# A change to a kernel

A Trainium2 kernel in raw Bass. Each change is traced through the code before it is run; then its result is given, and at the end why.

## The inputs

From the reference program:

~~~python
D_MODEL = 1024
BATCH = 1
SEQ = 1024
DEPTH = 2
DEC_BATCH = 8
DEC_SEQ = 8
PAST_LEN = 8192
PAGE_SIZE = 128
N_AB_LAYERS = (DEPTH + 1) // 2
N_CD_LAYERS = DEPTH // 2
D_A = D_MODEL // 2
CONV_A = 3
N_HEADS_B = 8
NOPE_DIM = 64
ROPE_DIM = 32
V_DIM = 64
Q_RANK = 384
KV_RANK = 256
ROPE_THETA = 10000.0
Q_BLOCK = 128
D_C = D_MODEL // 2
CONV_C = 31
D_D = D_MODEL // 2
G_D = 8
CHUNK = 128
D_FF = ((8 * D_MODEL // 3 + 255) // 256) * 256
D_IN_AB = 3 * D_A + Q_RANK + KV_RANK + ROPE_DIM
D_MIX_AB = D_A + N_HEADS_B * V_DIM
D_IN_CD = 2 * D_C + 2 * D_D
D_MIX_CD = D_C + D_D
EPS = 1e-6
NEG_INF = -1e30
SCALE_B = (NOPE_DIM + ROPE_DIM) ** -0.5
kernel_name = 'hybrid_shortconv_mla_conformer_gmlp_step'
~~~

The reference program's inputs, by name, type and shape:

~~~text
x_prompt: float32 [1, 1024, 1024]
x_sample: float32 [8, 8, 1024]
cache_ckv: float32 [1, 640, 128, 256]
cache_kpe: float32 [1, 640, 128, 32]
state_conv_a: float32 [1, 8, 2, 512]
state_conv_c: float32 [1, 8, 30, 512]
page_table: int32 [8, 64]
c_prompt: float32 [1, 1024]
c_sample: float32 [8, 1024]
w_mod: float32 [2, 1024, 6144]
b_mod: float32 [2, 6144]
norm_mix_pre: float32 [2, 1024]
norm_mix_post: float32 [2, 1024]
norm_ffn_pre: float32 [2, 1024]
norm_ffn_post: float32 [2, 1024]
w_in_ab: float32 [1, 1024, 2208]
conv_a_w: float32 [1, 3, 512]
q_norm: float32 [1, 384]
w_q_up: float32 [1, 384, 768]
kv_norm: float32 [1, 256]
w_kv_up: float32 [1, 256, 1024]
w_out_ab: float32 [1, 1024, 1024]
w_in_cd: float32 [1, 1024, 2048]
conv_c_w: float32 [1, 31, 512]
conv_c_b: float32 [1, 512]
ln_c_g: float32 [1, 512]
ln_c_b: float32 [1, 512]
ln_v_g: float32 [1, 512]
ln_v_b: float32 [1, 512]
w_spatial: float32 [1, 8, 128, 128]
b_spatial: float32 [1, 8, 128]
w_out_cd: float32 [1, 1024, 1024]
w_ffn_gate: float32 [2, 1024, 2816]
w_ffn_up: float32 [2, 1024, 2816]
w_ffn_down: float32 [2, 2816, 1024]
~~~

## The kernel

This version passes the check below. Parts that the changes do not touch are left out, as marked.

~~~python
from contextlib import ExitStack
import numpy as np
import concourse.bass as bass
from concourse import mybir
ALU = mybir.AluOpType
ACT = mybir.ActivationFunctionType
AX = mybir.AxisListType
F32 = mybir.dt.float32
F32R = mybir.dt.float32r
I32 = mybir.dt.int32
ds = bass.ds
P = 128
D = 1024
KD = D // P
NPR = 1024
NB, NT = 8, 8
NSA = NB * NT
T = NPR + NSA
# ... lines 19 to 21 left out
NH, NOPE, ROPE, VD = 8, 64, 32, 64
QR, KR = 384, 256
QH = NOPE + ROPE
# ... lines 25 to 34 left out
SCALE = float(QH) ** -0.5
NEG = -1e30
G4 = 4
NPAIR = NB // 2
HALF_PAGE = PAGE // 2
NG = HALF_PAGE // G4
NQK = 4
# ... lines 42 to 47 left out
M_SHM, M_SCM, M_GM, M_SHF, M_SCF, M_GF = 0, 8, 16, 24, 32, 40
NM = 48
class Link:
    def __init__(self, eng, sem, base=0):
        self.eng, self.sem, self.base, self.n = eng, sem, base, 0
    def __call__(self, ins):
        self.n += 1
        ins.then_inc(self.sem, 1)
        self.eng.wait_ge(self.sem, self.base + self.n)
# ... lines 57 to 63 left out
        self.cache_ckv = a["cache_ckv"]
        self.cache_kpe = a["cache_kpe"]
# ... lines 66 to 81 left out
        self.w_kv_up = a["w_kv_up"]
        self.w_out_ab = a["w_out_ab"]
# ... lines 84 to 110 left out
    def __init__(self, nc):
        super().__init__()
        self.owned = []
        self.callback(self.clear, nc)
# ... lines 115 to 117 left out
def sems(nc, cm, *names):
    made = [nc.alloc_semaphore(f"{n}_{nc.next_id()}") for n in names]
    cm.owned += made
    return made
def tile(nc, cm, name, shape, dt=F32, side="left"):
    return cm.enter_context(nc.sbuf_tensor(f"{name}_{nc.next_id()}", shape, dt, side=side))
# ... lines 124 to 127 left out
        ins = pe.matmul(c.ps[32 * q:32 * q + 32, bank, 0:Q], c.ones[:, 0:32], sq[:, q * Q:(q + 1) * Q],
                        start=start, stop=stop, skip_group_check=True)
# ... lines 130 to 132 left out
        ins = pe.matmul(c.ps[:, bank + q, 0:Q], c.first_rows[32 * q:32 * q + 32, :], packed[32 * q:32 * q + 32, :],
                        start=True, stop=True)
    return ins
class Stream:
    def __init__(self, c, cm, K, KM=P):
        nc = c.nc
        self.c, self.K = c, K
        self.raw = [tile(nc, cm, f"w_raw{u}", [P, K, KM]) for u in range(2)]
        self.w = [tile(nc, cm, f"w_split{u}", [P, 2, K, KM], F32R) for u in range(2)]
        self.loaded = sems(nc, cm, "w_loaded0", "w_loaded1")
        self.hi_done = sems(nc, cm, "w_hi0", "w_hi1")
        self.lo_done = sems(nc, cm, "w_lo0", "w_lo1")
        self.computed, self.emptied, self.passed = sems(nc, cm, "computed", "emptied", "passed")
    def set(self, u):
        return self.c.ps[:, 4 * u:4 * u + 4, 0:Q]
    def load(self, sp, u, turn, src, m=P):
# ... lines 149 to 151 left out
    def hi(self, act, u, turn, n, m=P):
# ... lines 153 to 155 left out
    def lo(self, pool, u, turn, m=P):
# ... lines 157 to 167 left out
    def products(self, pe, u, turn, n, HS, m=P):
# ... lines 169 to 171 left out
def three_pass(pe, ps, bank, w, HS, K, col, m, k0=0, k1=None):
# ... lines 173 to 182 left out
NSLOT, NRAW = 6, 2
# ... lines 184 to 213 left out
def stage_tail(c, HS, l, w_out, spill, nxt, out, ring, split, w_ahead):
    nc = c.nc
    Y = c.Y
# ... lines 217 to 221 left out
    with Stage(nc) as cm:
# ... lines 223 to 228 left out
        slots = [w[u][:, :, :] for u in range(NSLOT)]
# ... lines 230 to 247 left out
        sig_done, gated, hid_hi, hid_lo, y_set, f_squared, f_taken, turned, o_copied = sems(
            nc, cm, "sig_done", "gated", "hid_hi", "hid_lo", "y_set", "f_squared", "f_taken", "turned", "o_copied")
# ... lines 250 to 839 left out
        def _(dve):
# ... lines 841 to 883 left out
            def invert_x(p, q):
# ... lines 885 to 888 left out
                if q == 3:
                    layer, part, shift = nxt if p else (l, M_SCF, M_SHF)
                    step = Link(dve, s_step, 4 * p + 1)
# ... lines 892 to 1003 left out
            def step(i, fresh):
                gates(i, 0)
                for d in range(KD):
                    for q in range(4):
                        take(U.down(i, d, q), U.down(0, d, q), d, q, fresh)
                ups(i, 0)
                gates(i, 1)
                ups(i, 1)
# ... lines 1012 to 1107 left out
    for part, row, one in ((M_SCM, R_MIXPRE, True), (M_GM, R_MIXPOST, False), (M_SCF, R_FFNPRE, True),
                           (M_GF, R_FFNPOST, False)):
# ... lines 1110 to 1116 left out
MW = 512
NPANEL = 2 * 6 * D // MW
NFIRST = 4
CP = 32
KS = KA - 1
def panel_products(pe, c, bank, panel, k0, start, stop):
    for kk in range(4):
        ins = pe.matmul(c.ps[CP * kk:CP * kk + CP, bank, :], c.cpad[:, k0 + kk, :], panel[:, kk, :], start=start, stop=stop,
                        skip_group_check=True)
# ... lines 1126 to 1128 left out
def stage_begin(c, X, spill, x_spilled):
    nc = c.nc
    with Stage(nc) as cm:
# ... lines 1132 to 1139 left out
        XT = NPR // P
# ... lines 1141 to 1153 left out
        p_in = sems(nc, cm, *[f"panel_in{u}" for u in range(NFIRST)])
# ... lines 1155 to 1161 left out
        for r0, src in ((R_MIXPRE, c.norm_mix_pre), (R_MIXPOST, c.norm_mix_post),
                        (R_FFNPRE, c.norm_ffn_pre), (R_FFNPOST, c.norm_ffn_post),
                        (R_QN, c.q_norm), (R_KVN, c.kv_norm), (R_CB, c.conv_c_b),
                        (R_LG, c.ln_c_g), (R_LB, c.ln_c_b), (R_VG, c.ln_v_g), (R_VB, c.ln_v_b)):
# ... lines 1166 to 1208 left out
        def _(act):
            for v in range(4):
                src = c.x_prompt[0, v * 2 * P:(v + 1) * 2 * P, :].rearrange("(t p) d -> p t d", p=P)
# ... lines 1212 to 1215 left out
            for t in range(XT + 1):
# ... lines 1217 to 1220 left out
                src = x_nat[:, t, :] if t < XT else xs_nat[:, :]
# ... lines 1222 to 1243 left out
        def _(pe):
            pe.wait_ge(c_in, 48)
            for t in range(XT + 1):
# ... lines 1247 to 1250 left out
                for k in range(KD):
                    src = x_nat[:, t, k * P:(k + 1) * P] if t < XT else xs_nat[:, k * P:(k + 1) * P]
# ... lines 1253 to 1355 left out
def stage_front(c, HS, ya, cq, ckv, kq, tab, ctok, spill, x_spilled):
    nc = c.nc
    X = c.Y
# ... lines 1359 to 1363 left out
    NTL = NPR // P + 1
    units = [(t, q) for q in range(4) for t in range(NSL)] + [(t, q) for t in range(NSL, NFT) for q in range(4)]
    at = {u: n for n, u in enumerate(units)}
# ... lines 1367 to 1377 left out
    with Stage(nc) as cm:
# ... lines 1379 to 1417 left out
        def _(sp):
# ... lines 1419 to 1423 left out
            def load_panel(h):
# ... lines 1425 to 1428 left out
                src = c.w_mod[l].rearrange("(k p) n -> p k n", p=P)[:, 4 * (h % 2):4 * (h % 2) + 4, col:col + MW]
# ... lines 1430 to 1535 left out
        def _(act):
# ... lines 1537 to 1539 left out
            def high(q, k):
                n = Q if q < 3 else QP
                act.wait_ge(h_made, 8 * q + k + 1)
                t, bias, scale = hr[k % 4][:, 0:n], c.mod[:, M_SHM + k, 0:1], c.mod[:, M_SCM + k, 0:1]
# ... lines 1544 to 1620 left out
        def _(pool):
# ... lines 1622 to 1630 left out
            def add(n):
# ... lines 1632 to 1636 left out
                acc = ss[t == 4][:, qs(q)]
# ... lines 1638 to 1651 left out
        def _(dve):
# ... lines 1653 to 1672 left out
            def make_samples():
                step = Link(dve, s_step)
# ... lines 1675 to 1697 left out
            STEPS = 6
            def conv(j):
                step = Link(dve, conv_step, STEPS * j)
# ... lines 1701 to 1737 left out
            for n in range(N + 2):
# ... lines 1739 to 1748 left out
                if n in swap_at:
# ... lines 1750 to 1753 left out
                    dve.tensor_tensor(rs[64:96, qs(q)], c.ps[64:96, 5, 0:Q], tab[96:128, qs(q)], ALU.mult).then_inc(sin_set, 1)
# ... lines 1755 to 1768 left out
                if n < N and not by_act[n]:
                    empty(n)
            dve.wait_ge(p_set, NPL)
            scale_parts(dve, c, 0, (M_GM, M_SCF, M_GF))
# ... lines 1773 to 1786 stand in the diff
        q_sin = [work[:, u * T:(u + 1) * T] for u in range(2)]
        wq = work[:, 3 * NPR:3 * NPR + 3 * NH * P].rearrange("p (k h n) -> p k h n", k=3, h=NH)
        pr = [work[:, u * NPR:(u + 1) * NPR] for u in range(3)]
        pt = [work[:, (3 + u) * NPR:(4 + u) * NPR] for u in range(4)]
        wukT = [(tab, kq)[h // 4][0:NOPE, h % 4 * KR:(h % 4 + 1) * KR] for h in range(NH)]
        (kv_in, wq_in, swap_set, w_turned, w_copied, v_made, v_act, v_dve, k_made, k_act, k_dve, pe_set, q_made, q_act,
         q_sin_set, q_cos_set, q_roped, lat_made, lat_copied, qpe_set) = sems(
            nc, cm, "kv_in", "wq_in", "swap_set", "w_turned", "w_copied", "v_made", "v_act", "v_dve", "k_made", "k_act",
            "k_dve", "pe_set", "q_made", "q_act", "q_sin_set", "q_cos_set", "q_roped", "lat_made", "lat_copied", "qpe_set")
        (scored, masked, peaked, biased, exped, inverted, normed, turned, t_copied, valued, v_copied) = sems(
            nc, cm, "scored", "masked", "peaked", "biased", "exped", "inverted", "normed", "turned", "t_copied", "valued",
# ... lines 1798 to 1804 stand in the diff
            return u // 2 % NQ
        def pieces(u):
            n = (blk(u) + 1) * P
            return [(a, min(a + 512, n)) for a in range(0, n, 512)]
        first_piece = [0]
        for u in range(NU):
# ... lines 1811 to 1822 stand in the diff
            for h in range(NH):
                for k in range(2):
                    ins = pe.transpose(c.ps[0:NOPE, 4 + h // 2, (h % 2) * KR + k * P:(h % 2) * KR + (k + 1) * P],
                                       heads[:, k, h, 0:NOPE], c.ident)
# ... lines 1827 to 1858 left out
            def scores(u):
                h, b = head(u), blk(u)
                if u < 2:
                    pe.wait_ge(q_act, NH - 1)
                    pe.wait_ge(q_cos_set, NH - 1)
                else:
                    pe.wait_ge(exped, u - 1)
                if b == 0:
                    pe.wait_ge(q_roped, h + 1)
                    pe.wait_ge(pe_set, h + 1)
                for lo, hi in pieces(u):
                    ins = pe.matmul(sc[u % 2][:, lo:hi], qa[0:QH, h, b * P:(b + 1) * P], ka[0:QH, h, lo:hi],
                                    start=True, stop=True)
                ins.then_inc(scored, 1)
            def latents():
                pe.wait_ge(q_act, NH)
                pe.wait_ge(q_cos_set, NH)
# ... lines 1876 to 1880 left out
            def turn(u):
                pe.wait_ge(normed, u + 1)
                for j, (lo, hi) in enumerate(pieces(u)):
                    p = first_piece[u] + j
                    if p < 2:
                        pe.wait_ge(lat_copied, 2)
                    else:
                        pe.wait_ge(t_copied, p - 1)
# ... lines 1889 to 1899 stand in the diff
                        h = head(u)
                        ins = pe.matmul(c.ps[64 * e:64 * e + 64, 6 + m % 2, 0:P], va[:, k, h * VD:(h + 1) * VD],
                                        pt[u % 4][:, k * P:(k + 1) * P], start=(k == 0), stop=(k == b))
                ins.then_inc(valued, 1)
            scores(0)
            scores(1)
            latents()
# ... lines 1907 to 1912 stand in the diff
                    values((u - 2) // 2)
        @block.scalar
        def _(act):
            for t in range(0, NQ, 2):
                act.wait_ge(v_made, t + 1)
                act.activation(va[:, t, :], c.ps[:, t, :], ACT.Copy).then_inc(v_act, 1)
            for i in range(NH // 2):
                act.wait_ge(k_made, i + 1)
# ... lines 1921 to 1926 left out
            def exp(u):
                n = (blk(u) + 1) * P
                act.wait_ge(biased, u + 1)
                if u == 0:
                    act.wait_ge(q_roped, NH)
                if u >= 3:
                    act.wait_ge(turned, first_piece[u - 2])
                act.activation(pr[u % 3][:, 0:n], sc[u % 2][:, 0:n], ACT.Exp, bias=st[u % 4][:, 1:2], scale=SCALE,
                               accum_out=st[u % 4][:, 2:3]).then_inc(exped, 1)
            def copy_turned(u):
                if u >= 4:
                    act.wait_ge(valued, (u - 4) // 2 + 1)
                for j, (lo, hi) in enumerate(pieces(u)):
                    p = first_piece[u] + j
                    act.wait_ge(turned, p + 1)
                    act.activation(pt[u % 4][:, lo:hi], c.ps[:, 4 + p % 2, 0:hi - lo], ACT.Copy).then_inc(t_copied, 1)
            def copy_values(m):
                i, b = head(2 * m) // 2, blk(2 * m)
                act.wait_ge(valued, m + 1)
                act.activation(yb[:, i, b * P:(b + 1) * P], c.ps[:, 6 + m % 2, 0:P], ACT.Copy).then_inc(v_copied, 1)
            for u in range(NU + 3):
                if u < NU:
                    exp(u)
                if 2 <= u < NU + 2:
# ... lines 1951 to 1956 stand in the diff
            r = ROPE // 2
            for j in range(2):
                dve.tensor_copy(wq[:, :, :, QH + j * r:QH + (j + 1) * r],
                                wq[:, :, :, QH - (j + 1) * r:QH - j * r]).then_inc(swap_set, 1)
# ... lines 1961 to 1967 left out
            for i in range(NH // 2):
                dve.wait_ge(k_made, i + 1)
                dve.tensor_copy(ka[0:NOPE, 2 * i + 1, :].rearrange("p (a n) -> p a n", a=2),
                                c.ps[NOPE:P, 2 * i:2 * i + 2, :]).then_inc(k_dve, 1)
# ... lines 1972 to 1979 left out
            def maxes(u):
# ... lines 1981 to 1989 left out
                dve.tensor_reduce(s[:, 0:1], sc[u % 2][:, 0:n], AX.X, ALU.max).then_inc(peaked, 1)
                dve.wait_ge(peaked, u + 1)
                dve.tensor_scalar(s[:, 1:2], s[:, 0:1], -SCALE, None, ALU.mult).then_inc(biased, 1)
            def invert(u):
                s = st[u % 4]
                dve.wait_ge(exped, u + 1)
# ... lines 1996 to 1999 left out
            for k in range(2):
                dve.tensor_copy(qlat[:, k, :, :, :], c.ps[:, 4 + k, :].rearrange("p (h b t) -> p b h t", h=NH, b=NB)
                                ).then_inc(lat_copied, 1)
            for u in range(NU):
# ... lines 2004 to 2013 stand in the diff
                pool.tensor_tensor(qa[64:96, h, :], qa[64:96, h, :], q_sin[h % 2][64:96, :], ALU.add).then_inc(q_roped, 1)
            pool.wait_ge(q_roped, NH)
            for r in range(4):
                pool.tensor_copy(qpe[32 * r:32 * r + 32, :, :, :],
                                 qa[64:96, :, NPR:T].rearrange("p h (b t) -> p b h t", b=NB)).then_inc(qpe_set, 1)
                pool.wait_ge(qpe_set, r + 1)
            for u in range(NU):
                n = (blk(u) + 1) * P
# ... lines 2022 to 2028 stand in the diff
    H = G // 2
# ... lines 2030 to 2073 stand in the diff
                u, e = i % 2, slice(2 * i, 2 * i + 2)
# ... lines 2075 to 2115 stand in the diff
                i = h // NH_
                lo, hi = sorted((2 * h % 3, (2 * h + 1) % 3))
                pair = slice(lo, hi + 1, hi - lo)
                pe.wait_ge(q_in[i % 2], 272 * (i // 2) + 272)
                pe.wait_ge(turned, 2 * h + 2)
                pe.wait_ge(kturned, 2 * h + 2)
                if h >= 1:
                    pe.wait_ge(exped, h)
                for n in range(NCH + 1):
                    for a in range(4):
                        rows = slice(32 * a, 32 * a + 32)
                        for e in range(2):
                            keys = cT[rows, pair, e, :, 32 * n:32 * n + 32] if n < NCH else kT[rows, pair, e, :, :]
                            ins = pe.matmul(S_[64 * e:64 * e + 64, a, :].rearrange("p (s j i) -> p s j i", s=2, j=G4),
                                            q9[i % 2][rows, n, e, :], keys, start=(n == 0), stop=(n == NCH))
                ins.then_inc(scored, 1)
            def turn_p(h):
# ... lines 2133 to 2139 stand in the diff
                    ins = pe.transpose(PT_[:, j // G4, j % G4 * P:(j % G4 + 1) * P], pr[:, j * P:(j + 1) * P], c.ident)
                ins.then_inc(pt_turned, 1)
            def values(h):
                u = h % 2
                pe.wait_ge(pt_set, h + 1)
                if h == 0:
                    pe.wait_ge(own_ready, 1)
                if h >= 2:
                    pe.wait_ge(summed, h - 1)
                for j in range(2 * G4):
                    g = 2 * h + j // G4
# ... lines 2151 to 2169 stand in the diff
            pe.wait_ge(own_copied, 1)
# ... lines 2171 to 2177 stand in the diff
                values(h - 1)
            turn_p(H - 1)
            values(H - 1)
            pe.wait_ge(o_ready, 1)
            for k in range(2):
                for i in range(NPAIR):
# ... lines 2184 to 2194 stand in the diff
        def _(act):
            def copy_p(h):
                act.wait_ge(pt_turned, h + 1)
                if h >= 1:
                    act.wait_ge(valued, 2 * h)
                act.activation(pt.rearrange("p (r n) -> p r n", r=2), PT_, ACT.Copy).then_inc(pt_set, 1)
            def exps(h):
                u = h % 2
                act.wait_ge(biased, h + 1)
                prev = own_m[:, h // NH_:h // NH_ + 1] if h % NH_ == 0 else mx[1 - u][:, 0:1]
                act.activation(mx[u][:, 2:3], prev, ACT.Exp, bias=mx[u][:, 1:2], scale=SCALE)
                if h >= 1:
                    act.wait_ge(pt_turned, h)
# ... lines 2208 to 2217 stand in the diff
                exps(h)
                copy_p(h)
                if h in AHEAD:
                    t = AHEAD.index(h)
                    act.wait_ge(w_in[t], 16)
                    act.activation(ring[1][:, t, 0, :], ring[0][t][:, :], ACT.Copy).then_inc(w_hi, 1)
# ... lines 2224 to 2241 stand in the diff
                prev = own_m[:, h // NH_:h // NH_ + 1] if h % NH_ == 0 else mx[1 - u][:, 0:1]
                dve.wait_ge(scored, h + 1)
                dve.tensor_reduce(mx[u][:, 4:5], S_, AX.XY, ALU.max).then_inc(maxed, 1)
                dve.wait_ge(maxed, 2 * h + 1)
                dve.tensor_tensor(mx[u][:, 0:1], mx[u][:, 4:5], prev, ALU.max).then_inc(maxed, 1)
                dve.wait_ge(maxed, 2 * h + 2)
                dve.tensor_scalar(mx[u][:, 1:2], mx[u][:, 0:1], -SCALE, None, ALU.mult).then_inc(biased, 1)
            def sums(h):
                u, i = h % 2, h // NH_
                dve.wait_ge(valued, 2 * h + 2)
                if h >= 1:
                    dve.wait_ge(summed_l, h)
                dve.scalar_tensor_tensor(out=ls[:, i:i + 1], in0=ls[:, i:i + 1], scalar=mx[u][:, 2:3], in1=mx[u][:, 3:4],
                                         op0=ALU.mult, op1=ALU.add).then_inc(summed_l, 1)
                if h >= 1:
# ... lines 2257 to 2280 stand in the diff
            sums(H - 1)
            dve.wait_ge(summed_l, H)
            dve.reciprocal(ls[:, :], ls[:, :]).then_inc(inverted, 1)
            dve.wait_ge(inverted, 1)
            dve.wait_ge(summed, H)
            dve.tensor_tensor(acc[:, :, :], acc[:, :, :], ls[:, :].unsqueeze(2).broadcast_to([P, NPAIR, KR]),
# ... lines 2287 to 2299 left out
CD_ORDER = (2, 3, 0, 1)
CD_TILES = [(kind, j) for j in range(KA) for kind in ("g", "a")] + [("v", s) for s in CD_SLOT] + [("u", s) for s in CD_SLOT]
CD_COLUMN = {"a": 0, "g": DA, "u": 2 * DA, "v": 3 * DA}
NTL = NPR // P + 1
TOKENS = [NTL - 1] + list(range(NTL - 1))
# ... lines 2305 to 2308 left out
CD_AT = {u: n for n, u in enumerate(CD_UNITS)}
TAPS_P = (10, 11, 12, 13)
TAPS_V = tuple(CONVC - n for n in TAPS_P)
def stage_cd(c, HS, ring, w_next):
# ... lines 2313 to 2317 left out
    NV, NU = CD_AT["v", TOKENS[0], 0], CD_AT["u", 0, CD_ORDER[0]]
    NS = CD_AT["s", TOKENS[0], 0]
    at = CD_AT
    by_act = [u[0] in ("g", "v") for u in CD_UNITS]
    freed_count = [sum(b == by_act[n] for b in by_act[:n + 1]) for n in range(N)]
    HALF = NPR // 2
# ... lines 2324 to 2335 left out
    rows = {t: P if t < NTL - 1 else NSA for t in range(NTL)}
# ... lines 2337 to 2376 left out
    with Stage(nc) as cm:
# ... lines 2378 to 2380 left out
        bias = tile(nc, cm, "b_sp", [P, KA, P])
# ... lines 2382 to 2390 left out
        Y = c.Y
# ... lines 2392 to 2419 left out
        def z_ready(eng, j, q=3):
# ... lines 2421 to 2427 left out
        SCALE = {NU + 6: 0, NU + 7: 1, NU + 12: 2, NU + 13: 3}
# ... lines 2429 to 2437 left out
        def _(sp):
            def load(t):
                if t >= 2:
                    sp.wait_ge(w_lo, t - 1)
                if t < len(CD_TILES):
                    kind, j = CD_TILES[t]
                    src = w_cols(w_d, CD_COLUMN[kind] + j * P)
                else:
                    src = w_cols(w_next, (t - len(CD_TILES)) * P)
# ... lines 2447 to 2600 left out
        def _(act):
# ... lines 2602 to 2645 left out
            def normalise(i):
# ... lines 2647 to 2653 left out
                act.activation(vn[0:r, t, :], bank(NV + i)[0:r], ACT.Identity, bias=nmr[0:r, t:t + 1],
                               scale=rstd[0:r, t:t + 1]).then_inc(v_norm, 1)
# ... lines 2656 to 2757 left out
        def _(pool):
# ... lines 2759 to 2762 left out
            def add(m):
# ... lines 2764 to 2771 left out
                acc = pacc[j % 2][:, lo:hi]
# ... lines 2773 to 2825 left out
        def _(dve):
            def step(m):
                j, d, h = steps[m]
                if j == 0:
                    z_ready(dve, 0, 2 * h + 1)
                    if d >= 1:
                        dve.wait_ge(conv_step, m)
                else:
                    if d == 0:
                        z_ready(dve, j)
                        dve.wait_ge(y_set, j)
                    else:
                        dve.wait_ge(conv_step, m if j == 3 else m - 1)
                o0 = d if h == 0 else 0
                acc = c.ps[:, 6 + h, o0:HALF]
                src = z[j][:, h * HALF + o0 - d:(h + 1) * HALF - d]
                if d == 0:
                    cb = c.par[:, 1, R_CB + j:R_CB + j + 1]
                    ins = dve.tensor_scalar(acc, src, tap(j, d), cb, ALU.mult, ALU.add)
                else:
                    ins = dve.scalar_tensor_tensor(out=acc, in0=src, scalar=tap(j, d), in1=acc, op0=ALU.mult, op1=ALU.add)
                ins.then_inc(conv_step, 1)
# ... lines 2848 to 2900 left out
            def spatial(n):
# ... lines 2902 to 2909 left out
                for k in range(KA):
# ... lines 2911 to 2914 left out
                    else:
                        src = bank(n)[:, k * NSA:(k + 1) * NSA].rearrange("p (b t) -> p b t", b=NB)
# ... lines 2917 to 2936 left out
            def scale(i):
# ... lines 2938 to 3008 left out
def build(nc, a, o):
# ... lines 3010 to 3012 left out
    with ExitStack() as cm:
        c.ps = cm.enter_context(nc.psum_tensor("ps", [P, 8, 512], F32))
# ... lines 3015 to 3021 left out
        c.ckv_rows = tile(nc, cm, "ckv_rows", [P, NB, NG], I32)
        c.kpe_rows = tile(nc, cm, "kpe_rows", [P, NB, NQK], I32)
        c.Y = tile(nc, cm, "Y", [P, KD, T])
        c.raw_front = [tile(nc, cm, f"w_raw{u}", [P, KD * P]) for u in range(NRAW)]
# ... lines 3026 to 3033 left out
        c.decmask = c.cst[:, C_DEC:C_DEC + NPAIR * NSA]
        ya = c.Y[:, 0:KA, :]
        cq = c.Y[:, KA:KA + 3, :]
        kq = c.Y[:, KA + 3, :]
        with ExitStack() as sc:
            ckv = tile(nc, sc, "ckv", [P, 2, T])
            ctok = tile(nc, sc, "ckv_tok_s", [NSA, KR])
            tables = ExitStack()
            with ExitStack() as fr:
# ... lines 3043 to 3046 left out
                x_spilled = nc.alloc_semaphore("x_spilled")
                stage_begin(c, c.Y, spill, x_spilled)
                tab = tile(nc, tables, "rope", [P, T], side="right")
                HS = tile(nc, fr, "HS_in", [P, 2, KD, T], F32R, side="right")
                stage_front(c, HS, ya, cq, ckv, kq, tab, ctok, spill, x_spilled)
# ... lines 3052 to 3062 stand in the diff
        stage_cd(c, HS, ring, c.w_out_cd[0])
        stage_tail(c, HS, 1, c.w_out_cd[0], spill, None, True, ring, False, None)
def shape_constants():
# ... lines 3066 to 3072 left out
    for b in range(NB):
        own = (j[None, :] // NT == b) & (j[None, :] % NT <= t[:, None])
# ... lines 3075 to 3109 left out
~~~

## The check

Each version is built for the chip and then run in the instruction-level simulator with its race detector on. The run must end, and the outputs must be finite and agree with the reference within bounds. A version can fail by a data race, a semaphore race, a deadlock, NaN or inf, wrong values, a read of memory that it has not written, or a refusal by the build. The simulator fills memory that was never written with NaN and refuses most reads of bytes that still belong to an earlier tile.

## Change 1, to the kernel above

~~~diff
--- before.py
+++ after.py
@@ -1773,14 +1773,55 @@
             scale_parts(dve, c, 1, (M_SCM, M_GM, M_SCF, M_GF))
             dve.wait_ge(last_turned, 1)
             dve.tensor_copy(last_t[:, :], c.ps[0:18, 5, 0:DA]).then_inc(last_out, 1)
-def stage_attention(c, cq, ckv, kq, tab, yb, qlat, qpe):
+class FirstPages:
+    def __init__(self, c, cm):
+        nc = c.nc
+        self.pages = [c.raw_front[e][:, :].rearrange("p (j r) -> p j r", j=G4) for e in range(2)]
+        self.second = tile(nc, cm, "pages_ckv0", [P, 2, G4, KR])
+        self.kpe = tile(nc, cm, "pages_kpe0", [P, 2, NG // NQK, G4 * ROPE])
+        self.q_rows = tile(nc, cm, "q_rows0", [P, KR // 32 + 1, 2, NH * NT])
+        self.keys = tile(nc, cm, "k_all", [P, NH * NPR])
+        self.own_m = tile(nc, cm, "own_max", [P, NPAIR])
+        self.own_b = tile(nc, cm, "own_bias", [P, NPAIR])
+        self.sums = tile(nc, cm, "sum_all", [P, NPAIR])
+        self.first_in = nc.alloc_semaphore("first_pages_in")
+        self.second_in = nc.alloc_semaphore("second_pages_in")
+        self.kpe_in = nc.alloc_semaphore("first_kpe_in")
+        self.q_in = nc.alloc_semaphore("first_q_in")
+        self.turned = nc.alloc_semaphore("pages_turned")
+        self.kturned = nc.alloc_semaphore("kpe_turned")
+        self.sems = [self.first_in, self.second_in, self.kpe_in, self.q_in, self.turned, self.kturned]
+        n = 3 * 2 * G4 * KR
+        self.cT = self.keys[:, 0:n].rearrange("p (s e j r) -> p s e j r", s=3, e=2, j=G4)
+        m = n + 3 * 2 * G4 * ROPE
+        self.kT = self.keys[:, n:m].rearrange("p (s e j r) -> p s e j r", s=3, e=2, j=G4)
+        self.later_rows = self.keys[:, m:m + (KR // 32 + 1) * 2 * NH * NT].rearrange("p (n e r) -> p n e r", e=2, r=NH * NT)
+    def gather_pages(self, pool, c, out, g, e, done):
+        i, j = g // NG, g % NG
+        blocks = c.cache_ckv[0].rearrange("n (h k) r -> (n h) (k r)", h=2 * NG)
+        pool.indirect_dma_start(out.rearrange("p a r -> p (a r)"), None, blocks,
+                                bass.IndirectOffsetOnAxis(c.ckv_rows[:, 2 * i + e, j:j + 1], 0)).then_inc(done, 16)
+    def gather_kpe(self, pool, c, out, v, e, done):
+        i, q = v // NQK, v % NQK
+        blocks = c.cache_kpe[0].rearrange("n (h k) r -> (n h) (k r)", h=2 * NQK)
+        pool.indirect_dma_start(out.rearrange("p a d -> p (a d)"), None, blocks,
+                                bass.IndirectOffsetOnAxis(c.kpe_rows[:, 2 * i + e, q:q + 1], 0)).then_inc(done, 16)
+    def turn_pages(self, dve, g, e, src):
+        return dve.transpose(self.cT[:, g % 3, e, :, :].rearrange("p j r -> p (j r)"), src.rearrange("p j r -> p (j r)"))
+    def turn_kpe(self, dve, g, e, src):
+        return dve.transpose(self.kT[:, g % 3, e, :, :].rearrange("p j r -> p (j r)"), src[:, e, g % (NG // NQK), :])
+def load_rows(eng, q, qlat, e, a, done):
+    for j in range(4):
+        eng.dma_start(q[32 * a:32 * a + 32, j:KR // 32:4, :, :],
+                      qlat[32 * j:32 * j + 32, :, e, :, :].rearrange("p k b h t -> p k b (h t)")).then_inc(done, 16)
+def stage_attention(c, cq, ckv, kq, tab, yb, qlat, qpe, first):
     nc = c.nc
     NQ = NPR // P
     NU = NH * NQ
     NP2 = NU // 2
     with Stage(nc) as cm:
         qa = tile(nc, cm, "q_all", [P, NH, T])
-        ka = tile(nc, cm, "k_all", [P, NH, NPR])
+        ka = first.keys[:, :].rearrange("p (h n) -> p h n", h=NH)
         va = tile(nc, cm, "v_all", [P, NQ, NH * VD])
         work = tile(nc, cm, "work", [P, 7 * NPR])
         st = [tile(nc, cm, f"softmax{u}", [P, 4]) for u in range(4)]
@@ -1798,7 +1839,11 @@
             "v_copied")
         block = cm.enter_context(nc.Block())
         sc = [c.ps[:, 2 * u:2 * u + 2, :].rearrange("p a n -> p (a n)") for u in range(2)]
-        heads = c.wkv_all[:, :, :].rearrange("p k (h n) -> p k h n", n=P)
+        wkv_all = first.second[:, :, :, :].rearrange("p k j r -> p k (j r)")
+        own = c.ps[:, 7, 0:NPAIR * NSA]
+        own_p = ckv[:, 0, 0:NPAIR * NSA].rearrange("p (i n) -> p i n", i=NPAIR)
+        own_scored, own_step, own_exped = sems(nc, cm, "own_scored", "own_step", "own_exped")
+        heads = wkv_all.rearrange("p k (h n) -> p k h n", n=P)
         def head(u):
             return 2 * (u // (2 * NQ)) + u % 2
         def blk(u):
@@ -1811,12 +1856,18 @@
             first_piece.append(first_piece[-1] + len(pieces(u)))
         @block.sync
         def _(sp):
-            sp.dma_start(c.wkv_all[:, :, :], c.w_kv_up[0].rearrange("(k p) n -> p k n", p=P)).then_inc(kv_in, 16)
+            sp.dma_start(wkv_all, c.w_kv_up[0].rearrange("(k p) n -> p k n", p=P)).then_inc(kv_in, 16)
             for k in range(3):
                 sp.dma_start(wq[:, k, :, 0:QH], c.w_q_up[0, k * P:(k + 1) * P, :].rearrange("p (h n) -> p h n", n=QH)
                              ).then_inc(wq_in, 16)
             sp.wait_ge(kv_in, 16)
             sp.wait_ge(wq_in, 48)
+            sp.wait_ge(lat_copied, 2)
+            for a in range(4):
+                load_rows(sp, first.q_rows, qlat, slice(0, 2), a, first.q_in)
+            sp.wait_ge(qpe_set, 4)
+            sp.dma_start(first.q_rows[:, KR // 32, :, :], qpe[:, 0:2, :, :].rearrange("p b h t -> p b (h t)")
+                         ).then_inc(first.q_in, 16)
         @block.tensor
         def _(pe):
             pe.wait_ge(kv_in, 16)
@@ -1889,11 +1940,28 @@
                     for a in range(lo, hi, P):
                         ins = pe.transpose(c.ps[:, 4 + p % 2, a - lo:a - lo + P], pr[u % 3][:, a:a + P], c.ident)
                     ins.then_inc(turned, 1)
+            def own_scores():
+                pe.wait_ge(qpe_set, 4)
+                pe.wait_ge(v_copied, NP2 - 2)
+                for k in range(2):
+                    for i in range(NPAIR):
+                        for e in range(2):
+                            pe.matmul(own[64 * e:64 * e + 64, i * NSA:(i + 1) * NSA],
+                                      qlat[:, k, 2 * i + e, :, :].rearrange("p h t -> p (h t)"), ckv[:, k, NPR:T],
+                                      start=(k == 0), stop=False, skip_group_check=True)
+                for i in range(NPAIR):
+                    for e in range(2):
+                        ins = pe.matmul(own[64 * e:64 * e + 64, i * NSA:(i + 1) * NSA],
+                                        qpe[64:96, 2 * i + e, :, :].rearrange("p h t -> p (h t)"), kq[64:96, NPR:T],
+                                        start=False, stop=True, skip_group_check=True)
+                ins.then_inc(own_scored, 1)
             def values(m):
                 b = blk(2 * m)
                 pe.wait_ge(t_copied, first_piece[2 * m + 2])
                 if m >= 2:
                     pe.wait_ge(v_copied, m - 1)
+                if m == NP2 - 1:
+                    pe.wait_ge(own_exped, NPAIR)
                 for k in range(b + 1):
                     for e in range(2):
                         u = 2 * m + e
@@ -1907,6 +1975,8 @@
             for u in range(NU + 2):
                 if u + 2 < NU:
                     scores(u + 2)
+                if u == NU:
+                    own_scores()
                 if 1 <= u <= NU:
                     turn(u - 1)
                 if u >= 2 and (u - 2) % 2:
@@ -1951,6 +2021,12 @@
                     copy_turned(u - 2)
                 if u >= 4 and u % 2 == 0:
                     copy_values((u - 4) // 2)
+                if u == NU:
+                    act.wait_ge(own_step, 3)
+                    for i in range(NPAIR):
+                        act.activation(own_p[:, i, :], own[:, i * NSA:(i + 1) * NSA], ACT.Exp,
+                                       bias=first.own_b[:, i:i + 1], scale=SCALE, accum_out=first.sums[:, i:i + 1]
+                                       ).then_inc(own_exped, 1)
         @block.vector
         def _(dve):
             dve.wait_ge(wq_in, 48)
@@ -2004,10 +2080,33 @@
                 invert(u)
                 if u + 2 < NU:
                     maxes(u + 2)
+            step = Link(dve, own_step)
+            dve.wait_ge(own_scored, 1)
+            step(dve.tensor_tensor(own, own, c.decmask, ALU.add))
+            step(dve.tensor_reduce(first.own_m[:, :], own.rearrange("p (i n) -> p i n", i=NPAIR), AX.X, ALU.max))
+            step(dve.tensor_scalar(first.own_b[:, :], first.own_m[:, :], -SCALE, None, ALU.mult))
+            dve.wait_ge(scored, NU)
+            dve.wait_ge(first.kpe_in, 32)
+            for g in range(2):
+                dve.wait_ge(first.second_in if g else first.first_in, 32)
+                for e in range(2):
+                    ins = first.turn_pages(dve, g, e, first.second[:, e, :, :] if g else first.pages[e])
+                ins.then_inc(first.turned, 1)
+                for e in range(2):
+                    ins = first.turn_kpe(dve, g, e, first.kpe)
+                ins.then_inc(first.kturned, 1)
         @block.gpsimd
         def _(pool):
             for h in range(NH):
                 pool.tensor_copy(ka[64:96, h, :], kq[64:96, 0:NPR]).then_inc(pe_set, 1)
+            pool.wait_ge(pe_set, NH)
+            for e in range(2):
+                first.gather_kpe(pool, c, first.kpe[:, e, :, :], 0, e, first.kpe_in)
+            for e in range(2):
+                first.gather_pages(pool, c, first.pages[e], 0, e, first.first_in)
+            pool.wait_ge(k_made, NH // 2)
+            for e in range(2):
+                first.gather_pages(pool, c, first.second[:, e, :, :], 1, e, first.second_in)
             for h in range(NH):
                 pool.wait_ge(q_sin_set, h + 1)
                 pool.wait_ge(q_cos_set, h + 1)
@@ -2022,7 +2121,7 @@
                 pool.wait_ge(inverted, u + 1)
                 pool.tensor_scalar(pr[u % 3][:, 0:n], pr[u % 3][:, 0:n], st[u % 4][:, 3:4], None, ALU.mult
                                    ).then_inc(normed, 1)
-def stage_paged(c, ckv, kq, ctok, qlat, qpe, yb, ring, w_next):
+def stage_paged(c, ckv, ctok, qlat, qpe, yb, ring, w_next, first):
     nc = c.nc
     R = NH * NT
     G = NPAIR * NG
@@ -2030,44 +2129,44 @@
     NH_ = NG // 2
     W = 2 * G4 * P
     NCH = KR // 32
-    ckv_blocks = c.cache_ckv[0].rearrange("n (h k) r -> (n h) (k r)", h=2 * NG)
-    kpe_blocks = c.cache_kpe[0].rearrange("n (h k) r -> (n h) (k r)", h=2 * NQK)
     with Stage(nc) as cm:
-        NPB = 6
-        pg = [tile(nc, cm, f"pages_ckv{u}", [P, 2, G4, KR]) for u in range(NPB)]
-        pk = [tile(nc, cm, f"pages_kpe{u}", [P, 2, NG // NQK, G4 * ROPE]) for u in range(2)]
-        cT = tile(nc, cm, "ckv_t", [P, 3, 2, G4, KR])
-        kT = tile(nc, cm, "kpe_t", [P, 3, 2, G4, ROPE])
-        q9 = [tile(nc, cm, f"q_rows{u}", [P, NCH + 1, 2, R]) for u in range(2)]
+        NPB = 7
+        slots = [first.second] + [tile(nc, cm, f"pages_ckv{u}", [P, 2, G4, KR]) for u in range(1, NPB)]
+        pk = [first.kpe, tile(nc, cm, "pages_kpe1", [P, 2, NG // NQK, G4 * ROPE])]
+        cT, kT = first.cT, first.kT
+        q9 = [first.q_rows, first.later_rows]
         pr, pt = ckv[:, 0, 0:W], ckv[:, 1, 0:W]
         own_p = pr[:, 0:NPAIR * NSA].rearrange("p (i n) -> p i n", i=NPAIR)
         own_pt = pt[0:NSA, 0:NPAIR * P].rearrange("p (i n) -> p i n", i=NPAIR)
         acc = tile(nc, cm, "acc_all", [P, NPAIR, KR])
-        ls = tile(nc, cm, "sum_all", [P, NPAIR])
-        own_m = tile(nc, cm, "own_max", [P, NPAIR])
-        own_b = tile(nc, cm, "own_bias", [P, NPAIR])
+        ls, own_m = first.sums, first.own_m
+        wkv = cT[:, 0, :, :, :].rearrange("p e j r -> p (e j r)").rearrange("p (k n) -> p k n", k=2)
         olat = pt.rearrange("p (k h b t) -> p k h b t", k=2, h=NH, b=NB)
         mx = [tile(nc, cm, f"run{u}", [P, 5]) for u in range(2)]
         AHEAD = (3, 4)
         w_in = sems(nc, cm, "w_in0", "w_in1")
         w_hi, w_lo = sems(nc, cm, "w_hi", "w_lo")
-        p_in = sems(nc, cm, *[f"ckv_in{u}" for u in range(NPB)])
-        k_in = sems(nc, cm, *[f"kpe_in{u}" for u in range(2)])
-        q_in = sems(nc, cm, "q_in0", "q_in1")
-        (own_scored, own_step, own_exped, own_turned, own_copied, own_valued, own_ready,
-         turned, kturned, scored, maxed, biased, exped, pt_turned, pt_set, valued, summed, summed_l,
+        p_in = [first.second_in] + sems(nc, cm, *[f"ckv_in{u}" for u in range(1, NPB)])
+        k_in = [first.kpe_in] + sems(nc, cm, "kpe_in1")
+        q_in = [first.q_in] + sems(nc, cm, "q_in1")
+        turned, kturned = first.turned, first.kturned
+        cm.owned += first.sems
+        wkv_in, = sems(nc, cm, "wkv_in")
+        (own_turned, own_copied, own_valued, own_ready,
+         scored, maxed, biased, exped, pt_turned, pt_set, valued, summed, summed_l,
          inverted, o_ready, o_turned, o_copied, y_made, y_copied) = sems(
-            nc, cm, "own_scored", "own_step", "own_exped", "own_turned", "own_copied",
-            "own_valued", "own_ready", "turned", "kturned", "scored", "maxed", "biased", "exped",
+            nc, cm, "own_turned", "own_copied",
+            "own_valued", "own_ready", "scored", "maxed", "biased", "exped",
             "pt_turned", "pt_set", "valued", "summed", "summed_l", "inverted", "o_ready", "o_turned", "o_copied",
             "y_made", "y_copied")
         block = cm.enter_context(nc.Block())
         S_ = c.ps[:, 0:4, 0:KR]
         PT_ = c.ps[:, 4:6, :]
         O_ = [c.ps[:, 6 + u, 0:KR] for u in range(2)]
-        own = c.ps[:, 7, 0:NPAIR * NSA]
         ownT = c.ps[0:NSA, 4, :]
-        ownO = [c.ps[:, 5 + n // 2, n % 2 * KR:(n % 2 + 1) * KR] for n in range(NPAIR)]
+        ownO = [c.ps[:, 6 + n // 2, n % 2 * KR:(n % 2 + 1) * KR] for n in range(NPAIR)]
+        def page(g, e):
+            return first.pages[e] if g == 0 else slots[(g - 1) % NPB][:, e, :, :]
         @block.sync
         def _(sp):
             def rows(i):
@@ -2075,41 +2174,34 @@
                 if i >= 2:
                     sp.wait_ge(scored, NH_ * (i - 1))
                 for a in range(4):
-                    for j in range(4):
-                        sp.dma_start(q9[u][32 * a:32 * a + 32, j:NCH:4, :, :],
-                                     qlat[32 * j:32 * j + 32, :, e, :, :].rearrange("p k b h t -> p k b (h t)")
-                                     ).then_inc(q_in[u], 16)
+                    load_rows(sp, q9[u], qlat, e, a, q_in[u])
                 sp.dma_start(q9[u][:, NCH, :, :], qpe[:, e, :, :].rearrange("p b h t -> p b (h t)")).then_inc(q_in[u], 16)
-            rows(0)
-            rows(1)
+            sp.wait_ge(valued, 1)
             for t in range(2):
                 sp.dma_start(ring[0][t][:, :].rearrange("p (k n) -> p k n", k=KD), w_cols(w_next, t * P)).then_inc(w_in[t], 16)
+            rows(1)
             rows(2)
             rows(3)
+            sp.wait_ge(scored, H)
+            sp.dma_start(wkv, c.w_kv_up[0].rearrange("(k p) n -> p k n", p=P)).then_inc(wkv_in, 16)
         @block.gpsimd
         def _(pool):
-            for g in range(G):
+            for g in range(2, G):
                 if g % 2 == 0 and (g - NPB - 3) // 2 in AHEAD:
                     t = AHEAD.index((g - NPB - 3) // 2)
                     pool.wait_ge(w_hi, t + 1)
                     pool.tensor_tensor(ring[1][:, t, 1, :], ring[0][t][:, :], ring[1][:, t, 0, :].bitcast(F32), ALU.subtract
                                        ).then_inc(w_lo, 1)
-                i, j = g // NG, g % NG
-                if j % (NG // NQK) == 0:
+                if g % (NG // NQK) == 0:
                     v = g // (NG // NQK)
                     if v >= 2:
                         pool.wait_ge(kturned, (v - 1) * (NG // NQK))
                     for e in range(2):
-                        b, q = 2 * i + e, j // (NG // NQK)
-                        pool.indirect_dma_start(
-                            pk[v % 2][:, e, :, :].rearrange("p a d -> p (a d)"), None, kpe_blocks,
-                            bass.IndirectOffsetOnAxis(c.kpe_rows[:, b, q:q + 1], 0)).then_inc(k_in[v % 2], 16)
-                if g >= NPB:
+                        first.gather_kpe(pool, c, pk[v % 2][:, e, :, :], v, e, k_in[v % 2])
+                if g > NPB:
                     pool.wait_ge(valued, g - NPB + 1)
                 for e in range(2):
-                    pool.indirect_dma_start(
-                        pg[g % NPB][:, e, :, :].rearrange("p a r -> p (a r)"), None, ckv_blocks,
-                        bass.IndirectOffsetOnAxis(c.ckv_rows[:, 2 * i + e, j:j + 1], 0)).then_inc(p_in[g % NPB], 16)
+                    first.gather_pages(pool, c, page(g, e), g, e, p_in[(g - 1) % NPB])
         @block.tensor
         def _(pe):
             def scores(h):
@@ -2133,7 +2225,7 @@
                 u = h % 2
                 pe.wait_ge(exped, h + 1)
                 if h == 0:
-                    pe.wait_ge(own_ready, 1)
+                    pe.wait_ge(own_copied, 1)
                 else:
                     pe.wait_ge(pt_set, h)
                 for j in range(2 * G4):
@@ -2151,19 +2243,10 @@
                     m = P * (j if 2 * h % 3 < (2 * h + 1) % 3 else (j + G4) % (2 * G4))
                     for e in range(2):
                         ins = pe.matmul(O_[u][64 * e:64 * e + 64, :], pt[:, m + 64 * e:m + 64 * e + 64],
-                                        pg[g % NPB][:, e, j % G4, :], start=(j == 0), stop=(j == 2 * G4 - 1))
+                                        page(g, e)[:, j % G4, :], start=(j == 0), stop=(j == 2 * G4 - 1))
                     if j % G4 == G4 - 1:
                         ins.then_inc(valued, 1)
-            for i in range(NPAIR):
-                for e in range(2):
-                    b, o = 2 * i + e, own[64 * e:64 * e + 64, i * NSA:(i + 1) * NSA]
-                    for k in range(2):
-                        pe.matmul(o, qlat[:, k, b, :, :].rearrange("p h t -> p (h t)"), ckv[:, k, NPR:T],
-                                  start=(k == 0), stop=False)
-                    ins = pe.matmul(o, qpe[64:96, b, :, :].rearrange("p h t -> p (h t)"), kq[64:96, NPR:T],
-                                    start=False, stop=True)
-            ins.then_inc(own_scored, 1)
-            pe.wait_ge(own_exped, NPAIR)
+            scores(0)
             for i in range(NPAIR):
                 ins = pe.transpose(ownT[:, i * P:(i + 1) * P], own_p[:, i, :], c.ident)
             ins.then_inc(own_turned, 1)
@@ -2171,7 +2254,6 @@
             for i in range(NPAIR):
                 ins = pe.matmul(ownO[i], own_pt[:, i, :], ctok[:, :], start=True, stop=True)
             ins.then_inc(own_valued, 1)
-            scores(0)
             for h in range(1, H):
                 turn_p(h - 1)
                 scores(h)
@@ -2184,11 +2266,12 @@
                     ins = pe.transpose(c.ps[:, 5 + k, i * P:(i + 1) * P], acc[:, i, k * P:(k + 1) * P], c.ident)
             ins.then_inc(o_turned, 1)
             pe.wait_ge(o_copied, 1)
+            pe.wait_ge(wkv_in, 16)
             for h in range(NH):
                 e = 64 * (h % 2)
                 for k in range(2):
                     ins = pe.matmul(c.ps[e:e + 64, h % 2, (h // 2) * NSA:(h // 2 + 1) * NSA],
-                                    c.wkv_all[:, k, h * P + NOPE:(h + 1) * P],
+                                    wkv[:, k, h * P + NOPE:(h + 1) * P],
                                     olat[:, k, h, :, :].rearrange("p b t -> p (b t)"), start=(k == 0), stop=(k == 1))
             ins.then_inc(y_made, 1)
         @block.scalar
@@ -2208,10 +2291,6 @@
                 act.activation(pr.rearrange("p (j a i) -> p a j i", j=2 * G4, a=4),
                                S_.rearrange("p a (j i) -> p a j i", j=2 * G4), ACT.Exp, bias=mx[u][:, 1:2], scale=SCALE,
                                accum_out=mx[u][:, 3:4]).then_inc(exped, 1)
-            act.wait_ge(own_step, 3)
-            for i in range(NPAIR):
-                act.activation(own_p[:, i, :], own[:, i * NSA:(i + 1) * NSA], ACT.Exp, bias=own_b[:, i:i + 1],
-                               scale=SCALE, accum_out=ls[:, i:i + 1]).then_inc(own_exped, 1)
             act.wait_ge(own_turned, 1)
             act.activation(own_pt[:, :, :].rearrange("p i r -> p (i r)"), ownT, ACT.Copy).then_inc(own_copied, 1)
             for h in range(H):
@@ -2224,18 +2303,16 @@
         @block.vector
         def _(dve):
             def turn(g):
-                s, v = g % 3, g // (NG // NQK)
+                v = g // (NG // NQK)
                 if g >= 3:
                     dve.wait_ge(scored, (g - 3) // 2 + 1)
-                dve.wait_ge(p_in[g % NPB], 32 * (g // NPB) + 32)
+                dve.wait_ge(p_in[(g - 1) % NPB], 32 * ((g - 1) // NPB) + 32)
                 for e in range(2):
-                    ins = dve.transpose(cT[:, s, e, :, :].rearrange("p j r -> p (j r)"),
-                                        pg[g % NPB][:, e, :, :].rearrange("p j r -> p (j r)"))
+                    ins = first.turn_pages(dve, g, e, page(g, e))
                 ins.then_inc(turned, 1)
                 dve.wait_ge(k_in[v % 2], 32 * (v // 2) + 32)
                 for e in range(2):
-                    ins = dve.transpose(kT[:, s, e, :, :].rearrange("p j r -> p (j r)"),
-                                        pk[v % 2][:, e, g % (NG // NQK), :])
+                    ins = first.turn_kpe(dve, g, e, pk[v % 2])
                 ins.then_inc(kturned, 1)
             def maxes(h):
                 u = h % 2
@@ -2257,24 +2334,18 @@
                     dve.wait_ge(summed, h)
                 dve.scalar_tensor_tensor(out=acc[:, i, :], in0=acc[:, i, :], scalar=mx[u][:, 2:3], in1=O_[u],
                                          op0=ALU.mult, op1=ALU.add).then_inc(summed, 1)
-            step = Link(dve, own_step)
-            dve.wait_ge(own_scored, 1)
-            step(dve.tensor_tensor(own, own, c.decmask, ALU.add))
-            step(dve.tensor_reduce(own_m[:, :], own.rearrange("p (i n) -> p i n", i=NPAIR), AX.X, ALU.max))
-            step(dve.tensor_scalar(own_b[:, :], own_m[:, :], -SCALE, None, ALU.mult))
-            dve.wait_ge(own_valued, 1)
-            for i in range(NPAIR):
-                ins = dve.tensor_copy(acc[:, i, :], ownO[i])
-            ins.then_inc(own_ready, 1)
-            dve.wait_ge(own_ready, 1)
-            turn(0)
-            turn(1)
-            turn(2)
             for h in range(H):
                 maxes(h)
+                if h == 0:
+                    turn(2)
                 if 2 * h + 3 < G:
                     turn(2 * h + 3)
-                if h >= 1:
+                if h == 0:
+                    dve.wait_ge(own_valued, 1)
+                    for i in range(NPAIR):
+                        ins = dve.tensor_copy(acc[:, i, :], ownO[i])
+                    ins.then_inc(own_ready, 1)
+                else:
                     sums(h - 1)
                 if 2 * h + 4 < G:
                     turn(2 * h + 4)
@@ -3052,11 +3123,11 @@
             yb = c.Y[:, KA:KD, :]
             qlat = tile(nc, sc, "q_lat", [P, 2, NB, NH, NT])
             qpe = tile(nc, sc, "q_pe", [P, NB, NH, NT])
-            c.wkv_all = tile(nc, sc, "wkv_all", [P, 2, NH * P])
-            stage_attention(c, cq, ckv, kq, tab, yb, qlat, qpe)
+            first = FirstPages(c, sc)
+            stage_attention(c, cq, ckv, kq, tab, yb, qlat, qpe, first)
             tables.close()
             ring = (c.raw_front, tile(nc, cm, "w_ring", [P, 4, 2, KD * P], F32R, side="right"))
-            stage_paged(c, ckv, kq, ctok, qlat, qpe, yb, ring, c.w_out_ab[0])
+            stage_paged(c, ckv, ctok, qlat, qpe, yb, ring, c.w_out_ab[0], first)
         HS = tile(nc, cm, "HS", [P, 2, KD, T], F32R, side="right")
         ahead = [w_cols(c.w_in_cd[0], CD_COLUMN[kind] + P * j) for kind, j in CD_TILES[0:2]]
         stage_tail(c, HS, 0, c.w_out_ab[0], spill, (1, M_SCM, M_SHM), False, ring, True, ahead)
~~~

### Trace

1. The hunks, in order.
- `FirstPages`: takes `raw_front` for page group 0; adds `second`, `kpe`, `q_rows`, `keys`, `own_m`, `own_b`, `sums` and six semaphores; `cT`, `kT` and `later_rows` lie inside `keys`.
- `stage_attention` set-up: `ka` is a view of `keys`; `wkv_all` is a view of `second`; `own` is bank 7, columns 0:256; `own_p` is `ckv[:,0,0:256]`.
- sync: loads `q_rows`.
- tensor: `own_scores` at `u == NU`; an added wait in `values(31)`.
- scalar: four own exps at `u == NU`.
- vector: three own steps, then turns of groups 0 and 1.
- gpsimd: early gathers.
- `stage_paged`: `NPB` 7, slots shifted by one, `ownO` moved to banks 6 and 7, `scores(0)` first, `wkv` reloaded into `cT` slot 0, new vector order.
- `build`: `wkv_all` goes, `first` comes.

2. View sizes. `cT` takes 3·2·4·256 = 6144, `kT` ends at 6912, `later_rows` needs 9·2·64 = 1152 and ends at 8064, inside 8192. `second` holds 2·4·256 = 2048, which is `[2, 1024]` for `wkv_all`. All fit.

3. Does a gather into `second` hit weights still in use? It waits `k_made` at 4, the last K product. The transposes stand earlier in the PE stream, and the Trainium skill says on its TensorE page that matmuls complete in program order. The exact place of the V products is left out; the printed scalar code consumes `v_made` ahead of `k_made`, which agrees.

4. Do the early turns overwrite live keys? `dve.wait_ge(scored, NU)` stands before them, so all 64 score units have read `ka`. `first_in`, `second_in` and `kpe_in` each reach 32 from two gathers. Closed.

5. `q_rows`: four `load_rows` calls give 16 DMAs, plus one for `qpe`: 17·16 = 272, the value that `scores(0)` waits for. `lat_copied` 2 and `qpe_set` 4 guard the sources.

6. Bank 7 in time. NU = 64, NP2 = 32. At u = 63 PE issues `values(30)` on bank 6; at u = 64 it enters `own_scores`, waiting `v_copied` 30, so copies 0..29 are finished and bank 7 (last used by m = 29) is free. `values(31)` on bank 7 waits `own_exped` 4. The vector steps follow `own_scored`, and the exps follow `own_step` 3. No overlap.

7. Can that chain lock? ACT at u = 64 does `copy_turned(62)`, `copy_values(30)`, then waits for `own_step`. `values(30)` needs copies through unit 61, made at ACT u = 63. `own_scores` needs copy 29, made at ACT u = 62. DVE finishes `invert(63)` after the exp at u = 63. `turn(63)` needs copies through unit 62 for its second piece, which ACT makes ahead of the own wait. No cycle.

8. What does `own_scores` accumulate? Its loops are `for k in range(2): for i in range(NPAIR): for e in range(2):`, with `start=(k == 0), stop=False, skip_group_check=True`. Outputs are partitions 64e..64e+63, columns 64i..64i+63, all in bank 7. For e = 0, every i shares quadrants 0 and 1; for e = 1, quadrants 2 and 3.
- k = 0, i = 0: bits cleared in bank 7 for the two quadrants, columns 0:64 written, their bits set.
- k = 0, i = 1: `start` clears the bits of the whole bank again on the same quadrants, columns 0:64 included; columns 64:128 are set.
- k = 0, i = 2 and i = 3 repeat this. After the k = 0 pass only columns 192:256 have bits set.
- k = 1, i = 0, `start=False`: bits clear, so the product overwrites and the k = 0 product is lost. The same happens for i = 1 and i = 2. Only i = 3 adds.
- The `qpe` pass adds onto the bits set by k = 1.

The Trainium skill's PSUM page states exactly this: a second group's first matmul in a bank and quadrant clears the first group's bits, whose next matmul overwrites without an error.

9. Did the removed code do the same? No: it ran k = 0, k = 1 and `qpe` for one (i, e) before the next start, so no open group lost bits. `panel_products` keeps its groups in separate 32-partition quadrants, which is not this case. `skip_group_check=True` names no clearing of its own and so does not restore the bits.

10. Effect. Six of the eight decode batches get own-token scores from latent ranks 128..255 plus rope only, half of the 256 ranks missing. The values are finite. `own_m` comes from the same wrong scores, and `exps` and `sums` carry them consistently, so no NaN arises. Own tokens are at most 8 among 8192 past positions, so the error may be diluted, which leaves a relative change of perhaps a few percent. The kernel's split float32 products suggest tighter bounds.

11. Paged order. `scores(0)` needs `turned` 2, given by the previous stage. `exps(0)` overwrites `own_p` inside `pr`, but ACT first waits `own_turned`. `copy_p(0)` overwrites `own_pt`, and its `pt_turned` comes after the `ownO` matmuls on PE. `turn_p(0)` waits `own_copied` before bank 4. `values(0)` waits `own_ready` before bank 6, and `values(1)` comes later for bank 7. `ownO` pairs share banks but are single matmuls, so nothing is lost there.

12. Slots. g = 8 reuses slot 0 after `valued` 2, which is g = 1; its turn waits 32·(7//7)+32 = 64. `ring[0]` over `raw_front` waits `valued` 1, the last reader of group 0. The AHEAD trips fall at g = 16 and 18 with pages through 15 loaded, enough for h = 3 and 4. `wkv` loads after `scored` 32, and PE waits `wkv_in`. These close.

13. Ranking. No race, deadlock or unwritten read shows in the printed lines. The certain fault is step 8, present on every schedule: the own scores lose their first half for three of four pairs. The forecast is wrong finite decode values; the remaining doubt is only whether dilution keeps them in bounds.

Verdict before the run: it gives wrong values (chance of passing: 7 in 100).

### Result

The version failed with a data race.

~~~text
RaceCondition: Serialization hazard (Pool instruction with Q7 core 4 reading SBUF partitions 64-79 then Pool instruction with Q7 core 0 reading SBUF partitions 64-79): the earlier instruction completes at semaphore $103 >= 32 and engine Pool has only waited for $103 >= 0 when the current instruction issues; two Q7 cores both reading, or both writing, the same 16 SBUF partitions at the same time can corrupt data and hang the Pool engine (seen on trn2 hardware). Make the Pool engine wait for the earlier instruction's completion before it issues the current one.
Earlier instruction:
I-6457 :  PL DMACopy out=[dt.float32@pages_kpe0_3954_set+512:[[1024, 128], [1, 512]]] in=[dt.float32@cache_kpe_in_set:[[512, 5120], [1, 512]], dt.int32@kpe_rows_57_set+4:[[32, 128], [1, 1]], R[Pool_last_index_6455]] queue=qPoolDynamic mode=Copy oob_is_err=True cce_op=AluOpType.bypass single_packet=False ant_dge_precooked=False  update:S[first_kpe_in]+=16
Current instruction:
I-6473 :  PL TensorTensor wait:S[q_cos_set_3982]>=1 out=[dt.float32@q_all_3960_set+557056:[[8704, 32], [1, 1088]]] in=[dt.float32@q_all_3960_set+557056:[[8704, 32], [1, 1088]], dt.float32@work_3962_set+458752:[[7168, 32], [1, 1088]]] op=AluOpType.add  update:S[q_roped_3983]++1
~~~

## Trying a fix

The earlier instruction is the second `gather_kpe` (`pages_kpe0` at +512), whose Q7 core 4 reads partitions 64-79 of `kpe_rows`. The current one is the `pool.tensor_tensor` over `qa[64:96, h, :]`, whose cores are counted from partition 64, so core 0 reads 64-79. It waited for `q_cos_set`, while Pool had waited for $103, `first_kpe_in`, only to 0, not to 32. The change set this off by placing six gathers before the rope loop. The `ckv_rows` gathers counted by `first_in` and `second_in` carry the same hazard. The repair makes Pool wait for 32 on all three semaphores before that loop; waiting there, after all six are issued, lets them overlap. Separately, step 8's lost products in `own_scores` are mended: only i = 0 at k = 0 may clear bank 7's bits in each pair of quadrants.

~~~diff
--- before.py
+++ after.py
@@ -1949,5 +1949,5 @@
                             pe.matmul(own[64 * e:64 * e + 64, i * NSA:(i + 1) * NSA],
                                       qlat[:, k, 2 * i + e, :, :].rearrange("p h t -> p (h t)"), ckv[:, k, NPR:T],
-                                      start=(k == 0), stop=False, skip_group_check=True)
+                                      start=(k == 0 and i == 0), stop=False, skip_group_check=True)
                 for i in range(NPAIR):
                     for e in range(2):
@@ -2108,4 +2108,7 @@
             for e in range(2):
                 first.gather_pages(pool, c, first.second[:, e, :, :], 1, e, first.second_in)
+            pool.wait_ge(first.kpe_in, 32)
+            pool.wait_ge(first.first_in, 32)
+            pool.wait_ge(first.second_in, 32)
             for h in range(NH):
                 pool.wait_ge(q_sin_set, h + 1)
~~~

Two gathers bring each semaphore to exactly 32, so the three waits retire every earlier index read before the first partial-partition Pool operation. They need only `k_made`, already waited for, so no cycle appears. In `own_scores`, i = 0 clears the quadrants for each e; i = 1 to 3 then overwrite clear columns, and k = 1 and rope add. No space is added. The remaining risk is another hazard in the reordered paged stage or in left-out lines. Chance of passing: 77 in 100.

The patched version passed the check.

The run confirms that the patched version meets the check; it was not run on a chip. The waits cure the overlap and give up running the gathers beside the rope adds. The forecast's "first partial-partition Pool operation" is false: `pool.tensor_copy(ka[64:96, h, :], ...)` comes before the gathers, behind `pe_set`; the adds are the first such work after them. The run did not test the `start` hunk alone, so it does not prove its need under the check.

## Why change 1 failed

The rule that decides the case comes from the message: two Q7 cores may not both read the same 16 partitions at once, even where they share no tensor. Before the change no gather shared this stage with the Pool instructions that start at partition 64; the gathers stood in `stage_paged`, whose Pool arithmetic starts at 0. A chip could be harmed: the hazard is real on trn2.

The trace in hindsight. Step 3 took up a Pool gather but asked only whether it hits weights in `second`; step 4 counted the completions for the vector engine's waits alone; no step set the new gathers beside their next Pool neighbour, `pool.tensor_tensor(qa[64:96, h, :], ...)`. Step 13's "No race" thus rested on an unmade check. The printed code showed it: an offset operand over all partitions, an add starting at 64, and no Pool wait on `first_kpe_in`, `first_in` or `second_in`.

Step 13 was right that the version fails but forecast wrong values, and the run reported a race. Whether step 8's order of starts would also have failed the check is not shown: the patched version changed it together with the waits, and the lowering of `start` is not printed. By the Trainium skill's PSUM page, if `start` sets `first_mm`, a chip would lose those partial sums. Step 10's "few percent" had no arithmetic behind it.

To carry over. When a change places two Pool instructions, gathers included, so that both can be in flight, and their start partitions give the same 16 partitions to different Q7 cores, both reading or both writing them, check that Pool waits for the earlier one's completion before it issues the later one. This holds in either order, and even if the two only read and share no tensor.
